# A change to a kernel

A Trainium2 kernel in raw Bass. Each change is traced through the code before it is run; then its result is given, and at the end why.

## The inputs

From the reference program:

~~~python
D_MODEL = 1024
BATCH = 1
SEQ = 256
DEPTH = 1
CHUNK = 64
EPS = 1e-6
A_HEADS = 8
A_DK = 128
A_DV = 128
A_QK = A_HEADS * A_DK
A_V = A_HEADS * A_DV
CONV_W = 4
CONV_CH = 2 * A_QK + A_V
B_HEADS = 8
B_DK = 128
B_DV = 128
B_K = B_HEADS * B_DK
B_V = B_HEADS * B_DV
IN_SPLITS = (A_QK, A_QK, A_V, A_HEADS, A_HEADS, A_V, B_K, B_V, B_K, B_V, D_MODEL, D_MODEL)
IN_WIDTH = 3 * A_QK + 2 * A_V + 2 * A_HEADS + 2 * B_K + 2 * B_V + 2 * D_MODEL
N_KEYS = 128
N_EXPERTS = N_KEYS * N_KEYS
P_HEADS = 8
P_DKEY = 256
P_DHALF = P_DKEY // 2
P_TOPK = 16
P_TOKEN_BLOCK = 128
DEPTH_2 = 2
N_MIXERS = 2
N_POOL_LAYERS = (DEPTH_2 + 1) // 2
N_ATTN_LAYERS = DEPTH_2 // 2
ALPHA = (2.0 * DEPTH_2) ** 0.25
BETA = (8.0 * DEPTH_2) ** -0.25
LN_EPS = 1e-5
POOL_WINDOWS = (2, 4, 8, 16)
N_GROUPS = len(POOL_WINDOWS)
GROUP_W = D_MODEL // N_GROUPS
HEAD_DIM = 64
N_HEADS = D_MODEL // (2 * HEAD_DIM)
V_DIM = 2 * HEAD_DIM
D_ATTN = N_HEADS * V_DIM
Q_BLOCK = 128
NUM_BUCKETS = 32
def setup_inputs(seed=0):
    out = dict(first_inputs(seed))
    for name, value in second_inputs(seed + 1).items():
        if name != "x":
            out[name + "_2"] = value
    return out
def setup_inputs(seed=0):
    import zlib
    import numpy as np
    out = dict(_drawn_inputs(seed))
    spreads = {}
    factors = {'a_onorm': 3.794,
     'b_lower_bound': 4.545,
     'b_onorm': 3.921,
     'final_norm': 2.739,
     'pool_scale_2': 8.0,
     'subln_g_2': 8.0}
    for name, (base, spread) in spreads.items():
        noise = np.random.default_rng([zlib.crc32(name.encode()), seed]).standard_normal(out[name].shape)
        drawn = base * np.exp(spread * noise) if base else spread * noise
        out[name] = jnp.asarray(drawn.astype(out[name].dtype))
    for name, factor in factors.items():
        out[name] = (out[name] * factor).astype(out[name].dtype)
    return out
~~~

## The kernel

This version passes the check below. Parts that the changes do not touch are left out, as marked.

~~~python
from contextlib import ExitStack
import numpy as np
import concourse.bass as bass
from concourse import mybir
F32 = mybir.dt.float32
I32 = mybir.dt.int32
U32 = mybir.dt.uint32
ALU = mybir.AluOpType
ACT = mybir.ActivationFunctionType
AX_X = mybir.AxisListType.X
P = 128
D = 1024
# ... lines 13 to 21 left out
TOPK = 16
P_HEADS = 8
SLOTS = P_HEADS * TOPK
# ... lines 25 to 39 left out
WEIGHTS = [("conv", 6), ("a_gate", 2), ("b_f", 2), ("b_i", 2), ("b_q", 2), ("b_gate", 2), ("g_a", 2),
           ("g_b", 2), ("branch_a", 2), ("branch_b", 2), ("w_out", 2), ("w_pq", 4),
           ("ff0", FF_PANELS), ("down0", DOWN_PANELS), ("qk", 4), ("v", 2), ("w_o", 2),
           ("ff1", FF_PANELS), ("down1", DOWN_PANELS)]
BY_TILE = ("branch_a", "branch_b", "w_out", "w_pq")
_at = [x for x, _ in WEIGHTS].index(BY_TILE[0])
_one = WEIGHTS[_at:_at + len(BY_TILE)]
PLAN = (WEIGHTS[:_at] + [(f"{x}.{m}", n) for m in range(TILES) for x, n in _one]
# ... lines 48 to 54 left out
FIRST, N_PANELS = first_of(PLAN)
IN_WALL, WALL_PANELS = first_of(WEIGHTS)
COUNT = dict(PLAN)
WALL_AT = [IN_WALL[x.split(".")[0]] + q for x, n in PLAN for q in range(n)]
HALF_AT = {}
for _name, _n in PLAN:
    HALF_AT[_name] = sum(n for x, n in PLAN if FIRST[x] < FIRST[_name]
# ... lines 62 to 105 left out
        self.sem = ctx.enter_context(nc.semaphore(name))
# ... lines 107 to 111 left out
        self.sem = ctx.enter_context(nc.semaphore(name))
# ... lines 113 to 140 left out
class Core:
    def __init__(self, nc, ctx, dram):
        self.nc, self.dram = nc, dram
        self.sb = lambda name, shape, dt=F32: ctx.enter_context(nc.sbuf_tensor(name, shape, dt))
        self.panels = self.sb("panels", [P, 2, PANEL])
# ... lines 146 to 156 left out
        self.panel_done = sig("panel_done")
# ... lines 158 to 219 left out
    def part(self, m, n):
        return self.area(PARTS * D * m + D * n, HEADS, P)
    def row(self, m, n):
        return self.area(PARTS * D * m + D * n, D)
    def stream(self, sp, name, less=0):
        first, n = FIRST[name] + 2, min(COUNT[name], N_PANELS - FIRST[name] - 2) - less
        wall = self.dram["wall"]
        at = WALL_AT[first:first + max(n, 0)]
        if n // 2 > 1 and at == list(range(at[0], at[0] + n)):
            pair = wall[at[0]:at[0] + n // 2 * 2].rearrange("(g s) p n -> g s p n", s=2)
            with sp.Fori(0, n // 2) as i:
                for par in range(2):
                    slot = (first + par) % 2
                    sp.wait_ge(self.panel_done.sem, 2 * i + (first + par - 1))
# ... lines 234 to 238 left out
        for q in range(loaded, n):
            slot = (first + q) % 2
            sp.wait_ge(self.panel_done.sem, first + q - 1)
            sp.dma_start(self.panels[:, slot, :], wall[at[q]]).then_inc(self.panel_loaded[slot].sem, 16)
    def restart(self, sp, name):
        for q in range(2):
            at = FIRST[name] + q
            sp.dma_start(self.panels[:, at % 2, :], self.dram["wall"][WALL_AT[at]])\
              .then_inc(self.panel_loaded[at % 2].sem, 16)
    def wait_panel(self, pe, name, i, par):
        first = FIRST[name]
# ... lines 250 to 252 left out
    def products(self, pe, name, actT, channel_major):
        first = FIRST[name]
        base = list(self.bank_uses)
        def body(i, par):
            slot = self.wait_panel(pe, name, i, par)
            w = self.panels[:, slot, :].rearrange("p (k n) -> p k n", k=KC)
            for j in range(2):
# ... lines 260 to 271 left out
                mm.then_inc((self.half_done if j == 0 else self.panel_done).sem, 1)
        pairs(pe, COUNT[name], body)
        self._used(name)
    def _used(self, name):
        first = FIRST[name]
        for q in range(COUNT[name]):
            for j in range(2):
                self.bank_uses[2 * ((first + q) % 2) + j] += 1
    def product_beside(self, pe, n):
# ... lines 281 to 296 left out
        mm.then_inc((self.half_done if j == 0 else self.panel_done).sem, 1)
    def read_beside(self, act, n):
        name, q, j = BESIDE[n]
        bank = 2 * ((FIRST[name] + q) % 2) + j
        done = self.half_done if j == 0 else self.panel_done
        act.wait_ge(done.sem, (HALF_AT[name] if j == 0 else FIRST[name]) + q + 1)
# ... lines 303 to 311 left out
    def product_of_tile(self, pe, name, q, actT, channel_major):
# ... lines 313 to 326 left out
        mm.then_inc(self.panel_done.sem, 1)
    def products_of_tile(self, pe, name, actT, channel_major):
        for q in range(COUNT[name]):
            self.product_of_tile(pe, name, q, actT, channel_major)
    def evacuate(self, eng, name, read, halves=(0, 1)):
        first = FIRST[name]
        def body(i, par):
            slot = (first + par) % 2
            for j in halves:
                done = self.half_done if j == 0 else self.panel_done
# ... lines 337 to 339 left out
        pairs(eng, COUNT[name], body)
# ... lines 341 to 496 left out
def project(c):
# ... lines 498 to 502 left out
    with nc.Block() as block:
# ... lines 504 to 512 left out
            sp.dma_start(c.area(LOW_0, D), c.dram["rows"][ROW["b_low0"]]).then_inc(c.loaded.sem, 16)
            sp.dma_start(c.area(LOW_1, D), c.dram["rows"][ROW["b_low1"]]).then_inc(c.loaded.sem, 16)
# ... lines 515 to 542 left out
        def _(dve):
            dve.memset(raw[:, :, 0:3], 0.0).then_inc(c.next("zeros"), 1)
            def conv(i, par):
                slot = (FIRST["conv"] + par) % 2
# ... lines 547 to 560 left out
                                                               op0=ALU.mult, op1=ALU.add)
                            ins.then_inc(c.dve_chain.next(), 1)
            with dve.Fori(0, COUNT["conv"] // 2) as i:
                c.dve_chain.begin(i, 4 * 2 * CONV_W)
                for par in range(2):
                    conv(i, par)
            c.dve_chain.end(COUNT["conv"] // 2)
            dve.wait_ge(*c.dve_chain.made())
            dve.memset(c.small[:, 700:701], 0.0).then_inc(c.next("conv"), 1)
            dve.wait_ge(*c.loaded.count(128))
    c.loaded.base += 128
    c.end_stage()
class Units:
    def __init__(self, c, names):
        self.c, self.names = c, list(names)
        self.at = {x: i for i, x in enumerate(self.names)}
        assert len(self.at) == len(self.names)
        self.n = 0
    def bank(self, name):
        return 4 + 2 * (self.at[name] % 2)
    def view(self, name, groups=HEADS):
        b = self.bank(name)
        return self.c.ps[:, b:b + 2, :].rearrange("p b (g n) -> p (b g) n", g=groups // 2)
    def emptied(self, name):
        assert self.names[self.n] == name, (name, self.names[self.n])
        u = self.at[name]
        return self.c.pair_read[u % 2].count(u // 2)
    def filled(self):
        u, self.n = self.n, self.n + 1
        return self.c.pair_full[u % 2].sem
    def full(self, name):
        u = self.at[name]
        return self.c.pair_full[u % 2].count(u // 2 + 1)
    def freed(self, name):
        return self.c.pair_read[self.at[name] % 2].sem
    def read_out(self, name):
        u = self.at[name]
        return self.c.pair_read[u % 2].count(u // 2 + 1)
    def close(self):
        n = len(self.names)
        assert self.n == n, (self.n, n)
        for p in range(2):
            self.c.pair_full[p].base += (n + 1 - p) // 2
            self.c.pair_read[p].base += (n + 1 - p) // 2
def norm_gate_act(c, act, o, stat, squared, turn_no):
    act.activation(squared, o, ACT.Square).then_inc(c.next("o_squares"), 1)
    act.wait_ge(*c.count("o_mean", turn_no))
    act.activation(stat[:, 16:24], stat[:, 8:16], ACT.Sqrt).then_inc(c.next("o_root"), 1)
def norm_gate_dve(c, dve, o, gate, which, stat, squared, turn_no, eps=EPS, done=None):
    def step(ins):
        ins.then_inc(c.dve_chain.next(), 1)
        dve.wait_ge(*c.dve_chain.made())
    dve.wait_ge(*c.count("o_squares", turn_no))
    step(dve.tensor_reduce(stat[:, 0:8], squared, AX_X, ALU.add))
    dve.tensor_scalar(stat[:, 8:16], stat[:, 0:8], 1.0 / DH, eps, ALU.mult, ALU.add).then_inc(c.next("o_mean"), 1)
    step(dve.tensor_tensor(o, o, spread(c.onorm[:, which, :], HEADS), ALU.mult))
    dve.wait_ge(*c.count("o_root", turn_no))
    step(dve.reciprocal(stat[:, 24:32], stat[:, 16:24]))
    step(dve.tensor_tensor(o, o, along(stat[:, 24:32], DH), ALU.mult))
    if gate is not None:
        dve.tensor_tensor(gate, gate, o, ALU.mult).then_inc(c.next(done), 1)
def gated_norm_scalar(c, act, of, m, o, stat, squared):
    act.activation(squared, o, ACT.Square).then_inc(c.up(f"{of}_squares"), 1)
    act.wait_ge(*c.at(f"{of}_mean", m))
    act.activation(stat[:, 16:24], stat[:, 8:16], ACT.Sqrt).then_inc(c.up(f"{of}_root"), 1)
def gated_norm_vector(c, dve, of, m, o, gate, which, stat, squared):
    def step(ins):
        ins.then_inc(c.dve_chain.next(), 1)
        dve.wait_ge(*c.dve_chain.made())
    dve.wait_ge(*c.at(f"{of}_squares", m))
    step(dve.tensor_reduce(stat[:, 0:8], squared, AX_X, ALU.add))
    dve.tensor_scalar(stat[:, 8:16], stat[:, 0:8], 1.0 / DH, EPS, ALU.mult, ALU.add)\
       .then_inc(c.up(f"{of}_mean"), 1)
    step(dve.tensor_tensor(o, o, spread(c.onorm[:, which, :], HEADS), ALU.mult))
    step(dve.tensor_tensor(gate, gate, o, ALU.mult))
    dve.wait_ge(*c.at(f"{of}_root", m))
    step(dve.reciprocal(stat[:, 24:32], stat[:, 16:24]))
    dve.tensor_tensor(gate, gate, along(stat[:, 24:32], DH), ALU.mult).then_inc(c.up(f"{of}_done"), 1)
GROUP = 2
ADD_EVERY = 4
# ... lines 641 to 650 stand in the diff
        nc = c.nc
        self.c = c
        self.diags = [c.row(0, DIAGS)[:, P * n:P * (n + 1)] for n in range(DIAG_RING)]
        self.experts, self.gates, self.dots_at, self.weights = (
            c.area(KEPT + 256 * n, TILES, SLOTS) for n in range(4))
        sem = lambda name: ctx.enter_context(nc.semaphore(name))
        self.dotted, self.added, self.summed = sem("row_dotted"), sem("row_added"), sem("row_summed")
        self.gelu_made, self.weight_made, self.diag_made = sem("gelu_made"), sem("weight_made"), sem("diag_made")
        flat = c.panels.rearrange("p s n -> p (s n)")
        in_panels = [flat[:, UV * n:UV * (n + 1)] for n in range(4)]
        in_tile0 = [c.area(UV * n, UV) for n in range(4)]
        in_tile1 = [c.area(PARTS * D + D + UV * n, UV) for n in range(3)]
        in_scratch = [c.area(SCRATCH + UV * n, UV) for n in range(6)]
        self.bufs = in_panels + in_tile0 + in_tile1 + in_scratch
        self.row_in = [sem(f"row_in{n}") for n in range(len(self.bufs))]
        self.panel_bufs, end = range(4), 2 * SLOTS
        self.spans = {n: [(0, PANELS_UNTIL), (SLOTS, end)] for n in self.panel_bufs}
        self.spans.update({n: [(CHOICE_FREE, end)] for n in range(4, 7)})
        self.spans.update({7: [(0, end)], 8: [(DELTA_FREE, end)], 9: [(PARTS_FROM, end)], 10: [(PARTS_FROM, end)]})
        self.spans.update({n: [(SLOTS + CHOICE_FREE, end)] for n in range(11, 14)})
        self.spans.update({14: [(DELTA_FREE, end)], 15: [(DELTA_FREE, end)], 16: [(0, end)]})
        self.place()
        self.at_engine = {"pool": 0, "dve": 0, "act": 0, "pe": 0}
    def place(self):
        last = {n: n - len(self.bufs) for n in range(len(self.bufs))}
        turns = [0] * len(self.bufs)
        self.buf_of, self.before, self.turn = [], [], []
        for r in range(2 * SLOTS):
            if r == PANELS_UNTIL:
                self.panel_slots = [last[n] for n in self.panel_bufs]
            free = [n for n in last if any(a <= r < b for a, b in self.spans[n])]
            n = min(free, key=last.get)
            self.buf_of.append(n)
            self.before.append(last[n])
            last[n] = r
            turns[n] += 1
            self.turn.append(turns[n])
    def of_pe(self, r):
        return r - -(-r // ADD_EVERY)
    def wait_used(self, eng, r):
        if r % ADD_EVERY == 0:
            eng.wait_ge(self.added, r // ADD_EVERY + 1)
        else:
            eng.wait_ge(self.summed, self.of_pe(r) + 1)
    def gpsimd(self, pool):
        for r in range(2 * SLOTS):
            m, q = divmod(r, SLOTS)
            if q % QUARTER == 0:
# ... lines 699 to 706 stand in the diff
                pool.wait_ge(*self.c.at("hgrn_done", 1))
            if self.before[r] >= 0:
                self.wait_used(pool, self.before[r])
            pool.indirect_dma_start(
                out=self.bufs[self.buf_of[r]], out_offset=None, in_=self.c.dram["expert_uv"],
                in_offset=bass.IndirectOffsetOnAxis(ap=self.experts[:, m, q:q + 1].bitcast(U32), axis=0),
            ).then_inc(self.row_in[self.buf_of[r]], 16)
    def vector(self, dve):
        for r in range(2 * SLOTS + BEHIND):
            if r < 2 * SLOTS:
                self.dot(dve, r)
            if r >= BEHIND and (r - BEHIND) % ADD_EVERY == 0:
                self.add(dve, r - BEHIND)
            yield r + 1
    def dot(self, dve, r):
        m, q = divmod(r, SLOTS)
        u = self.bufs[self.buf_of[r]][:, 0:D]
        dve.wait_ge(self.row_in[self.buf_of[r]], 16 * self.turn[r])
        dve.scalar_tensor_tensor(out=u, in0=u, scalar=1.0, in1=self.c.row(m, H2), op0=ALU.mult, op1=ALU.mult,
                                 accum_out=self.dots_at[:, m, q:q + 1]).then_inc(self.dotted, 1)
    def add(self, dve, r):
        m, q = divmod(r, SLOTS)
        v = self.bufs[self.buf_of[r]][:, D:UV].rearrange("p (a b) -> p a b", b=P)
        y = self.y(m)
        dve.wait_ge(self.weight_made, r + 1)
        if q == 0:
            dve.wait_ge(self.c.panel_done.sem, FIRST[f"w_pq.{m}"] + COUNT[f"w_pq.{m}"])
            ins = dve.tensor_scalar(y, v, self.weights[:, m, q:q + 1], None, ALU.mult)
        else:
            dve.wait_ge(self.added, r // ADD_EVERY)
            ins = dve.scalar_tensor_tensor(out=y, in0=v, scalar=self.weights[:, m, q:q + 1], in1=y,
                                           op0=ALU.mult, op1=ALU.add)
        ins.then_inc(self.added, 1)
    def y(self, m):
        return self.c.xT[:, :, m * P:(m + 1) * P]
    def scalar(self, act):
        for r in range(2 * SLOTS + BEHIND):
            if r % GROUP == GROUP - 1 and r < 2 * SLOTS:
                m, q = divmod(r + 1 - GROUP, SLOTS)
                if q % QUARTER == 0:
                    act.wait_ge(*self.c.at("gates_made", m, q // QUARTER + 1))
                self.weigh(act, r + 1 - GROUP)
            yield r + 1
    def weigh(self, act, first):
        m, q = divmod(first, SLOTS)
        act.wait_ge(self.dotted, first + GROUP)
        hidden = self.dots_at[:, m, q:q + GROUP]
        act.activation(hidden, hidden, ACT.Gelu).then_inc(self.gelu_made, 1)
        act.wait_ge(self.gelu_made, first // GROUP + 1)
        for k in range(GROUP):
            act.activation(self.weights[:, m, q + k:q + k + 1], self.gates[:, m, q + k:q + k + 1], ACT.Copy,
                           scale=self.dots_at[:, m, q + k:q + k + 1]).then_inc(self.weight_made, 1)
        for k in range(GROUP):
            r = first + k
            if r % ADD_EVERY == 0:
                continue
            act.wait_ge(self.weight_made, r + 1)
            if self.of_pe(r) >= DIAG_RING:
                act.wait_ge(self.summed, self.of_pe(r) + 1 - DIAG_RING)
            act.activation(self.diags[self.of_pe(r) % DIAG_RING], self.c.mat("ident"), ACT.Copy,
                           scale=self.weights[:, m, q + k:q + k + 1]).then_inc(self.diag_made, 1)
    def tensor(self, pe):
        for r in range(2 * SLOTS + BEHIND):
            if r >= BEHIND and (r - BEHIND) % ADD_EVERY:
                self.sum(pe, r - BEHIND)
            yield r + 1
    def sum(self, pe, r):
        m, q = divmod(r, SLOTS)
        v = self.bufs[self.buf_of[r]][:, D:UV]
        banks = [1 - m, 3 - m]
        if q == 1:
            for b in banks:
                pe.wait_ge(self.c.bank_read[b].sem, self.c.bank_uses[b])
        pe.wait_ge(self.diag_made, self.of_pe(r) + 1)
        for half, b in enumerate(banks):
            mm = pe.matmul(self.c.ps[:, b, :], self.diags[self.of_pe(r) % DIAG_RING],
                           v[:, half * HALF:(half + 1) * HALF], start=(q == 1), stop=(q == SLOTS - 1))
        mm.then_inc(self.summed, 1)
def finish_vector(c, dve):
    rows = c.experts
    for m in range(TILES):
        end = (m + 1) * SLOTS
# ... lines 789 to 806 left out
CHOOSE_UNITS = {f"scores{j}": [f"scores{j}"] for j in range(4)}
# ... lines 808 to 819 left out
        self.S = slot(STATE_A)
# ... lines 821 to 986 left out
    ones, ident, after = c.mat("ones"), c.mat("ident"), c.mat("after")
# ... lines 988 to 1089 left out
        self.S = slot(STATE_B)
# ... lines 1091 to 1101 left out
    act.activation(t.k_t, t.f, ACT.Copy, scale=-1.0, bias=1.0).then_inc(c.up("k_b"), 1)
# ... lines 1103 to 1227 left out
        pe.wait_ge(*un.emptied(name(f"o.{ch}")))
        for h in range(HEADS):
            out = un.view(name(f"o.{ch}"))[:, h, :]
            pe.matmul(out, t.q_dec[:, h, :], t.S[:, h, :], start=True, stop=False)
            mm = pe.matmul(out, t.a_qk[r, h, :], t.v[r, h, :], start=False, stop=True)
        mm.then_inc(un.filled(), 1)
        heads(f"s.{ch}", lambda h: t.k_dec[r, h, :], lambda h: t.v[r, h, :])
        yield f"os{ch}"
        pe.wait_ge(*un.read_out(name(f"s.{ch}")))
    yield "gate"
class Tile:
    def __init__(self, c, m):
        base = SCRATCH if m else 0
        slot = lambda n, *shape: c.area(base + D * n, *shape)
        self.o_a, self.o_b, self.g_a, self.g_b = (c.row(m, a) for a in (GATE_A, GATE_B, MIX_A, MIX_B))
        self.aT, self.bT, self.mixT = (slot(n, KC, P) for n in (1, 2, 3))
        self.norm_row, self.squared = slot(4, D), slot(5, D)
        self.h2, self.x = c.row(m, H2), c.x[:, m, :]
        self.h2T = c.xT[:, :, m * P:(m + 1) * P]
        self.stat = c.small[:, 400 + 4 * m:404 + 4 * m]
        at = lambda n, *shape: c.area(base + 512 * n, *shape)
        self.qT = [at(n, 4, P) for n in (0, 1)]
        self.scores = [at(n, 4, N_KEYS) for n in (2, 3)]
        self.keys = slot(2, 2 * P_HEADS, N_KEYS)
        self.left, self.cand = at(8, 4, N_KEYS), at(9, 2, TOPK * TOPK)
        self.cand_left, self.hot = at(10, 2, TOPK * TOPK), at(8, 2, TOPK, TOPK)
        tops = base + 512 * 11
        self.top, self.best = c.area(tops, 4, TOPK), c.area(tops + 128, 2, TOPK)
        self.top_at, self.best_at = c.area(tops + 64, 4, TOPK), c.area(tops + 160, 2, TOPK)
        self.half_at = [c.area(tops + 192 + 32 * n, 2, TOPK) for n in range(2)]
        self.named = [c.area(tops + 256 + 32 * n, 2, TOPK) for n in range(2)]
        self.top_key = c.area(tops + 320, 4, TOPK)
        self.iota, self.total = c.small[:, IOTA:IOTA + TOPK], c.small[:, 408 + 8 * m:416 + 8 * m]
        self.experts = c.area(KEPT, TILES, SLOTS)[:, m]
        self.gates = c.area(KEPT + 256, TILES, P_HEADS, TOPK)[:, m]
        self.first = FIRST[f"branch_a.{m}"]
        self.names = [f"{x}.{m}" for x in ("branch_a", "branch_b", "w_out")]
        self.pq = f"w_pq.{m}"
        self.un = lambda name: f"choose{m}.{name}"
def tile_tensor(c, m, pe):
    t, un = Tile(c, m), c.un
    pe.wait_ge(*c.at("delta_done", m))
    turn_tile(c, pe, t.o_a)
    yield "turn_a"
    pe.wait_ge(*c.at("hgrn_done", m))
    turn_tile(c, pe, t.o_b)
    turned_b = [(b, c.bank_uses[b]) for b in (0, 2)]
    yield "turn_b"
    c.products_of_tile(pe, t.names[0], t.aT, channel_major=False)
    yield "a"
    for b, n in turned_b:
        pe.wait_ge(c.bank_read[b].sem, n)
    c.products_of_tile(pe, t.names[1], t.bT, channel_major=False)
    c.uses_at[f"mix.{m}"] = list(c.bank_uses)
    yield "b"
    pe.wait_ge(*c.at("mix", m))
    turn_tile(c, pe, t.g_a)
    yield "mix"
    wait_turned_tile_read(c, pe)
    c.products_of_tile(pe, t.names[2], t.mixT, channel_major=False)
    c.uses_at[f"out.{m}"] = list(c.bank_uses)
    yield "out"
    pe.wait_ge(*c.at("h2", m))
    turn_tile(c, pe, t.h2)
    yield "norm"
    wait_turned_tile_read(c, pe)
    pq_at = {}
    def project(j):
        c.product_of_tile(pe, t.pq, j, t.h2T, channel_major=True)
        bank = 2 * ((FIRST[t.pq] + j) % 2)
        pq_at[j] = bank, c.bank_uses[bank]
        if j == 3:
            c.uses_at[f"pq.{m}"] = list(c.bank_uses)
    def score(j):
        x = t.un(f"scores{j}")
        if j == 0:
            pe.wait_ge(*c.keys_loaded.count(16 * (m + 1)))
        bank, n = pq_at[j]
        pe.wait_ge(c.bank_read[bank].sem, n)
        pe.wait_ge(*un.emptied(x))
# ... lines 1308 to 1321 stand in the diff
        yield f"best{j}"
        yield f"name{j}"
def tile_scalar(c, m, act):
    t, un = Tile(c, m), c.un
    if m:
        act.wait_ge(*c.at("hgrn_done", m))
    yield "turn_a"
    if m == 0:
        act.wait_ge(*c.at("hgrn_done", m))
    read_turned_tile(c, act, t.aT, 4 * m)
    yield "turn_b"
    read_turned_tile(c, act, t.bT, 4 * m + 1)
    yield "a"
    yield "b"
    read_turned_tile(c, act, t.mixT, 4 * m + 2)
    yield "mix"
    yield "out"
    for b in (0, 2):
        act.wait_ge(c.bank_read[b].sem, c.uses_at[f"out.{m}"][b])
    act.activation(t.squared, t.x, ACT.Square, accum_out=t.stat[:, 0:1]).then_inc(c.up("x_squares"), 1)
    act.wait_ge(*c.at("x_mean", m))
    act.activation(t.stat[:, 2:3], t.stat[:, 1:2], ACT.Sqrt).then_inc(c.up("x_root"), 1)
    read_turned_tile(c, act, t.h2T, 4 * m + 3)
    yield "norm"
    def project(j):
        act.wait_ge(c.panel_done.sem, FIRST[t.pq] + j + 1)
        bank = 2 * ((FIRST[t.pq] + j) % 2)
        if j >= 2:
            act.wait_ge(*un.full(t.un(f"scores{j - 2}")))
        act.activation(t.qT[j % 2], c.ps[:, bank, :].rearrange("p (k t) -> p k t", k=4),
                       ACT.Copy).then_inc(c.bank_read[bank].sem, 1)
    def score(j):
        x = t.un(f"scores{j}")
        act.wait_ge(*un.full(x))
# ... lines 1356 to 1369 stand in the diff
        act.wait_ge(*c.at("best_less_max", m, j + 1))
        gates = t.gates[:, 2 * j:2 * j + 2, :]
        act.activation(gates, gates, ACT.Exp).then_inc(c.up("gate_exp"), 1)
        yield f"best{j}"
        yield f"name{j}"
def tile_vector(c, m, dve):
    t, un, chain = Tile(c, m), c.un, c.dve_chain
    def step(ins):
        ins.then_inc(chain.next(), 1)
        dve.wait_ge(*chain.made())
    yield "turn_a"
    yield "turn_b"
    for n, gate in enumerate((t.g_a, t.g_b)):
        for q in range(2):
            dve.wait_ge(c.panel_done.sem, t.first + 2 * n + q + 1)
            bank = 2 * ((t.first + q) % 2)
            at = gate[:, q * HALF:(q + 1) * HALF]
            dve.tensor_tensor(at, at, c.ps[:, bank, :], ALU.mult).then_inc(c.bank_read[bank].sem, 1)
        if n == 0:
            yield "a"
    for b in (0, 2):
        dve.wait_ge(c.bank_read[b].sem, c.uses_at[f"mix.{m}"][b])
    dve.tensor_tensor(t.g_a, t.g_a, t.g_b, ALU.add).then_inc(c.up("mix"), 1)
    yield "b"
    yield "mix"
    for q in range(2):
        dve.wait_ge(c.panel_done.sem, t.first + 4 + q + 1)
        bank = 2 * ((t.first + q) % 2)
        at = c.x[:, m, q * HALF:(q + 1) * HALF]
        dve.tensor_tensor(at, at, c.ps[:, bank, :], ALU.add).then_inc(c.bank_read[bank].sem, 1)
    yield "out"
    dve.wait_ge(*c.at("x_squares", m))
    dve.tensor_scalar(t.stat[:, 1:2], t.stat[:, 0:1], 1.0 / D, EPS, ALU.mult, ALU.add).then_inc(c.up("x_mean"), 1)
    dve.wait_ge(*c.at("x_root", m))
    step(dve.reciprocal(t.stat[:, 3:4], t.stat[:, 2:3]))
    dve.wait_ge(*c.norm_row_loaded.count(16 * (m + 1)))
# ... lines 1406 to 1413 stand in the diff
            dve.max(top[:, g, 0:8], values[:, g, :]).then_inc(chain.next(), 1)
        dve.wait_ge(*chain.made())
        for g in range(groups):
            dve.match_replace(left[:, g, :], top[:, g, 0:8], values[:, g, :], LOWEST).then_inc(chain.next(), 1)
            dve.max_index(at[:, g, 0:8], top[:, g, 0:8], values[:, g, :]).then_inc(chain.next(), 1)
        dve.wait_ge(*chain.made())
        for g in range(groups):
            dve.max(top[:, g, 8:16], left[:, g, :]).then_inc(chain.next(), 1)
        dve.wait_ge(*chain.made())
        for g in range(groups):
            dve.max_index(at[:, g, 8:16], top[:, g, 8:16], left[:, g, :]).then_inc(chain.next(), 1)
        dve.wait_ge(*chain.made())
    pairs_of = t.top.rearrange("p (h s) k -> p h s k", s=2)
    keys_of = t.top_key.rearrange("p (h s) k -> p h s k", s=2)
    shape = [P, 2, TOPK, TOPK]
# ... lines 1429 to 1436 stand in the diff
        top16(t.scores[j % 2], t.left, t.top, t.top_at, 4)
        step(dve.tensor_tensor(t.cand.rearrange("p h (a b) -> p h a b", a=TOPK),
                               pairs_of[:, :, 0, :].unsqueeze(3).broadcast_to(shape),
                               pairs_of[:, :, 1, :].unsqueeze(2).broadcast_to(shape), ALU.add))
        yield f"top{j}"
        top16(t.cand, t.cand_left, t.best, t.best_at, 2)
        dve.tensor_tensor(gates, t.best, t.best[:, :, 0:1].broadcast_to([P, 2, TOPK]),
                          ALU.subtract).then_inc(c.up("best_less_max"), 1)
        yield f"best{j}"
        dve.tensor_scalar(halves[0], where, 4, None, ALU.logical_shift_right).then_inc(chain.next(), 1)
        dve.tensor_scalar(halves[1], where, TOPK - 1, None, ALU.bitwise_and).then_inc(chain.next(), 1)
        step(dve.tensor_copy(t.top_key, t.top_at.bitcast(U32)))
        for n in range(2):
            dve.tensor_copy(t.half_at[n], halves[n]).then_inc(chain.next(), 1)
        dve.wait_ge(*chain.made())
        for n in range(2):
            spot = t.half_at[n].unsqueeze(3).broadcast_to(shape)
            lists = keys_of[:, :, n, :].unsqueeze(2).broadcast_to(shape)
            step(dve.tensor_tensor(t.hot, spot, t.iota.unsqueeze(1).unsqueeze(1).broadcast_to(shape),
                                   ALU.is_equal))
            step(dve.tensor_tensor(t.hot, t.hot, lists, ALU.mult))
            step(dve.tensor_reduce(t.named[n], t.hot, AX_X, ALU.add))
        step(dve.scalar_tensor_tensor(out=t.named[0], in0=t.named[0], scalar=float(N_KEYS), in1=t.named[1],
                                      op0=ALU.mult, op1=ALU.add))
        dve.tensor_copy(t.experts[:, QUARTER * j:QUARTER * (j + 1)].bitcast(U32),
                        t.named[0].rearrange("p h k -> p (h k)")).then_inc(c.up("experts_named"), 1)
        dve.wait_ge(*c.at("gate_exp", m, j + 1))
        step(dve.tensor_reduce(total, gates, AX_X, ALU.add))
        step(dve.reciprocal(total, total))
        dve.wait_ge(*c.at("experts_named", m, j + 1))
        dve.tensor_tensor(gates, gates, along(total, TOPK), ALU.mult).then_inc(c.up("gates_made"), 1)
        yield f"name{j}"
def beside_tensor(c, pe):
    for n in range(len(BESIDE)):
        c.product_beside(pe, n)
        if BESIDE[n][1:] == (1, 1):
            c.uses_at[BESIDE[n][0]] = list(c.bank_uses)
        yield n
def beside_scalar(c, act):
    for n in range(len(BESIDE)):
        c.read_beside(act, n)
        yield n
def mixers_sync(c, sp):
    rows = c.experts
    for name in ("b_f", "b_i", "b_q", "b_gate", "g_a", "g_b"):
        c.stream(sp, name)
    for m in range(TILES):
        t = Tile(c, m)
        if m:
            for r in rows.panel_slots:
                rows.wait_used(sp, r)
            c.restart(sp, t.names[0])
        sp.wait_ge(*c.at("hgrn_done", m))
        sp.dma_start(t.norm_row, c.dram["rows"][ROW["norm2"]]).then_inc(c.norm_row_loaded.sem, 16)
        for name in t.names:
            c.stream(sp, name)
        sp.wait_ge(c.panel_done.sem, FIRST[t.pq])
        sp.dma_start(t.keys, c.dram["sub_keys"]).then_inc(c.keys_loaded.sem, 16)
        c.stream(sp, t.pq, less=2)
    sp.wait_ge(*c.at("delta_done", 1))
    c.load_ahead(sp, c.area(FINAL_G, D), c.dram["rows"][ROW["final_norm"]])
def mixers_order():
    order, slots = [], [0]
    def part(of, *stops):
        for stop in stops:
            order.append((of, stop))
    def rows(n, most=SLOTS):
        n = min(n, most - slots[0])
        if n > 0:
            slots[0] += n
            order.append(("rows", slots[0]))
    beside = iter(range(len(BESIDE)))
    def panel(n=1):
        for _ in range(n):
            order.append(("beside", next(beside)))
    panel()
    part("delta0", "norm")
    panel()
    part("delta0", "turn")
    part("delta0", "decay")
    panel()
    part("delta0", "kk")
    panel()
    part("hgrn0", "f")
    part("delta0", "P0", "XY0")
    panel()
    for l in range(1, LEVELS):
        part("delta0", f"P{l}")
        panel()
        part("delta0", f"XY{l}")
        panel()
    part("delta0", "uw")
    panel()
    for ch in range(2):
        part("delta0", f"ws{ch}", f"os{ch}")
    panel()
    part("delta0", "gate")
    part("hgrn0", "k_t")
    part("delta1", "norm")
    panel()
    part("hgrn0", "span0")
    part("delta1", "turn")
    part("hgrn0", "a0")
    part("delta1", "decay", "kk")
    panel()
    for l in range(1, LEVELS):
        part("hgrn0", f"span{l}")
        panel()
        part("hgrn0", f"a{l}")
    part("hgrn0", "ends")
    part("tile0", "turn_a")
    part("hgrn0", "os0", "os1")
    part("delta1", "P0", "XY0")
    part("hgrn0", "gate")
    part("delta1", "P1")
    part("tile0", "turn_b", "a")
    part("delta1", "XY1")
    part("tile0", "b")
    part("delta1", "P2")
    part("tile0", "mix")
    part("delta1", "XY2")
    part("tile0", "out")
# ... lines 1559 to 1578 stand in the diff
    part("hgrn1", "span0")
    rows(3)
    part("hgrn1", "a0")
    rows(3)
    for l in range(1, LEVELS):
        part("hgrn1", f"span{l}")
        rows(3)
        part("hgrn1", f"a{l}")
        rows(3)
    part("hgrn1", "ends")
    rows(3)
    for ch in range(2):
        part("hgrn1", f"os{ch}")
        rows(3)
    part("hgrn1", "gate")
    rows(3)
    part("tile1", "turn_a")
    rows(3)
    part("tile1", "turn_b")
    rows(PANELS_UNTIL + 4 - slots[0])
    part("tile1", "a")
    rows(4)
    part("tile1", "b")
    rows(4)
    part("tile1", "mix")
    rows(2)
    part("tile1", "out")
    rows(4)
    part("tile1", "norm")
    rows(2)
    part("tile1", "pq0", "scores0")
# ... lines 1610 to 1615 stand in the diff
        part("tile1", f"best{j}")
        rows(2)
# ... lines 1618 to 1624 stand in the diff
    rows(2 * SLOTS, 2 * SLOTS + BEHIND)
    part("finish", 1)
    return order
def units_in(order):
    units = []
    for of, stop in order:
        table = {"delta": DELTA_UNITS, "hgrn": HGRN_UNITS, "tile": CHOOSE_UNITS}.get(of[:-1], {})
        units += [f"{'choose' if of.startswith('tile') else of[:-1]}{of[-1]}.{x}" for x in table.get(stop, [])]
    return units
def walk(order, programs):
    for of, stop in order:
        if of in programs:
            for reached in programs[of]:
                if reached == stop:
                    break
            else:
                raise AssertionError((of, stop))
def mixers(c):
    nc, order = c.nc, mixers_order()
    c.un = Units(c, units_in(order))
    with nc.Block() as block:
        @block.tensor
        def _(pe):
            programs = {"rows": c.experts.tensor(pe), "beside": beside_tensor(c, pe)}
            for m in range(TILES):
                programs.update({f"delta{m}": delta_tensor(c, m, pe), f"hgrn{m}": hgrn_tensor(c, m, pe),
                                 f"tile{m}": tile_tensor(c, m, pe)})
            walk(order, programs)
        @block.sync
        def _(sp):
            mixers_sync(c, sp)
        @block.gpsimd
        def _(pool):
            c.experts.gpsimd(pool)
        @block.scalar
        def _(act):
            programs = {"rows": c.experts.scalar(act), "beside": beside_scalar(c, act)}
            for m in range(TILES):
                programs.update({f"delta{m}": delta_scalar(c, m, act), f"hgrn{m}": hgrn_scalar(c, m, act),
                                 f"tile{m}": tile_scalar(c, m, act)})
            walk(order, programs)
        @block.vector
        def _(dve):
            programs = {"rows": c.experts.vector(dve), "finish": finish_vector(c, dve)}
            for m in range(TILES):
                programs.update({f"delta{m}": delta_vector(c, m, dve), f"hgrn{m}": hgrn_vector(c, m, dve),
                                 f"tile{m}": tile_vector(c, m, dve)})
            walk(order, programs)
    c.un.close()
    c.turned.base += 16
    for name, n in c.risen.items():
        assert n == TILES * PER_TILE.get(name, 1) or n == 1, (name, n)
def pooling(c):
    nc = c.nc
    mats = c.area(POOL_AT, TILES * len(WINDOWS), T)
    w = c.area(POOL_AT + 8 * T, 2 * len(WINDOWS), 2 * P)
    scale, pooled = c.area(POOL_AT + 8 * T + 16 * P, D), c.area(6 * D, KC, T)
    mixed = c.area(8 * D, TILES, D)
    with nc.Block() as block:
        @block.sync
        def _(sp):
            c.restart(sp, "ff0")
            c.load_norm_rows(sp, "mix0")
        @block.tensor
        def _(pe):
            pe.wait_ge(c.pool_loaded.sem, 48)
            for n in range(KC):
                for m in range(TILES):
                    mm = pe.matmul(c.ps[:, n // 2, (n % 2) * T:(n % 2 + 1) * T], c.x[:, m, n * P:(n + 1) * P],
                                   mats[:, m * len(WINDOWS) + n // 2, :], start=(m == 0), stop=(m == TILES - 1))
                if n % 2:
                    mm.then_inc(c.next("pooled"), 1)
            for m in range(TILES):
                for g in range(len(WINDOWS)):
                    pe.wait_ge(*c.count("pooled_read", g + 1))
                    for k in range(2):
                        mm = pe.matmul(c.ps[:, 4 + 2 * m + g // 2, (g % 2) * T:(g % 2 + 1) * T],
                                       pooled[:, 2 * g + k, m * P:(m + 1) * P], w[:, 2 * g + k, :],
                                       start=(k == 0), stop=(k == 1))
                mm.then_inc(c.next("mixed"), 1)
# ... lines 1705 to 1722 left out
def feed_forward(c, i):
# ... lines 1724 to 1727 left out
    uses, first = list(c.bank_uses), FIRST[up]
    with nc.Block() as block:
# ... lines 1730 to 1735 left out
        def _(pe):
            c.products(pe, up, c.xT, channel_major=True)
            for n in range(FF_T):
# ... lines 1739 to 1750 left out
                if n % 4 == 3 or n == FF_T - 1:
                    mm.then_inc(c.panel_done.sem, 1)
# ... lines 1753 to 1759 left out
        def _(dve):
# ... lines 1761 to 1765 left out
            dve.wait_ge(c.panel_done.sem, FIRST[down] + COUNT[down])
# ... lines 1767 to 1772 left out
def attention(c):
# ... lines 1774 to 1789 left out
    with nc.Block() as block:
# ... lines 1791 to 1839 left out
        def _(act):
# ... lines 1841 to 1846 left out
            for m in range(TILES):
                act.wait_ge(*c.count("s_less_top", m + 1))
                act.activation(s[m], s[m], ACT.Exp).then_inc(c.next("p"), 1)
                for j in range(2):
                    done, at = (c.half_done, HALF_AT["v"]) if j == 0 else (c.panel_done, FIRST["v"])
                    act.wait_ge(done.sem, at + m + 1)
                    bank = 2 * ((FIRST["v"] + m) % 2) + j
# ... lines 1854 to 1918 left out
def build(nc, dram, out):
    with ExitStack() as ctx:
# ... lines 1921 to 1923 left out
        project(c)
# ... lines 1925 to 1937 left out
def laid_out(inputs):
# ... lines 1939 to 1943 left out
    wall += [panel_columns(a[n][0]) for n in ("w_branch_a", "w_branch_b", "w_out", "w_pq")]
# ... lines 1945 to 1957 left out
    rows = [a["b_lower_bound"][0], a["b_lower_bound"][1], a["norm2"][0], a["final_norm"], a["pool_scale_2"][0]]
# ... lines 1959 to 1996 left out
~~~

## The check

Each version is built for the chip and then run in the instruction-level simulator with its race detector on. The run must end, and the outputs must be finite and agree with the reference within bounds. A version can fail by a data race, a semaphore race, a deadlock, NaN or inf, wrong values, a read of memory that it has not written, or a refusal by the build. The simulator fills memory that was never written with NaN and refuses most reads of bytes that still belong to an earlier tile.

## Change 1, to the kernel above

~~~diff
--- before.py
+++ after.py
@@ -641,10 +641,10 @@
 DIAG_RING = 8
 BEHIND = 3
 UV = 2 * D
-PANELS_UNTIL = 64
-PARTS_FROM = 64
+PANELS_UNTIL = 72
+PARTS_FROM = 72
 CHOICE_FREE = 40
-DELTA_FREE = 0
+DELTA_FREE = 26
 QUARTER = SLOTS // 4
 class Experts:
     def __init__(self, c, ctx):
@@ -699,8 +699,8 @@
                 pool.wait_ge(*self.c.at("experts_named", m, q // QUARTER + 1))
             if q == CHOICE_FREE:
                 pool.wait_ge(*self.c.at("experts_named", m, 4))
-            if r == SLOTS:
-                pool.wait_ge(self.c.panel_done.sem, FIRST["w_pq.1"] + COUNT["w_pq.1"])
+            if q == 0:
+                pool.wait_ge(self.c.panel_done.sem, FIRST[f"w_pq.{m}"] + COUNT[f"w_pq.{m}"])
             if r == DELTA_FREE:
                 pool.wait_ge(*self.c.at("delta_done", 1))
             if r == PARTS_FROM:
@@ -1308,14 +1308,14 @@
         for k in range(4):
             mm = pe.matmul(un.view(x)[:, k, :], t.qT[j % 2][:, k, :], t.keys[:, 4 * j + k, :], start=True, stop=True)
         mm.then_inc(un.filled(), 1)
-    project(0)
-    yield "pq0"
-    score(0)
-    yield "scores0"
     for j in range(4):
-        if j < 3:
-            project(j + 1)
-            yield f"pq{j + 1}"
+        project(j)
+        yield f"pq{j}"
+        if j < 2:
+            score(j)
+            yield f"scores{j}"
+    for j in range(4):
+        if j in (1, 2):
             score(j + 1)
             yield f"scores{j + 1}"
         yield f"top{j}"
@@ -1356,14 +1356,14 @@
         if j >= 2:
             act.wait_ge(*c.at("best_less_max", m, j - 1))
         act.activation(t.scores[j % 2], un.view(x)[:, 0:4, :], ACT.Copy).then_inc(un.freed(x), 1)
-    project(0)
-    yield "pq0"
-    score(0)
-    yield "scores0"
     for j in range(4):
-        if j < 3:
-            project(j + 1)
-            yield f"pq{j + 1}"
+        project(j)
+        yield f"pq{j}"
+        if j < 2:
+            score(j)
+            yield f"scores{j}"
+    for j in range(4):
+        if j in (1, 2):
             score(j + 1)
             yield f"scores{j + 1}"
         yield f"top{j}"
@@ -1406,8 +1406,10 @@
     dve.scalar_tensor_tensor(out=t.h2, in0=t.x, scalar=t.stat[:, 3:4], in1=t.norm_row,
                              op0=ALU.mult, op1=ALU.mult).then_inc(c.up("h2"), 1)
     yield "norm"
-    yield "pq0"
-    yield "scores0"
+    for j in range(4):
+        yield f"pq{j}"
+        if j < 2:
+            yield f"scores{j}"
     def top16(values, left, top, at, groups):
         at = at.bitcast(U32)
         for g in range(groups):
@@ -1429,8 +1431,7 @@
     where = t.best_at.bitcast(U32)
     halves = [x.bitcast(U32) for x in t.named]
     for j in range(4):
-        if j < 3:
-            yield f"pq{j + 1}"
+        if j in (1, 2):
             yield f"scores{j + 1}"
         gates, total = t.gates[:, 2 * j:2 * j + 2, :], t.total[:, 2 * j:2 * j + 2]
         dve.wait_ge(*un.read_out(t.un(f"scores{j}")))
@@ -1559,20 +1560,24 @@
     part("delta1", "P3")
     part("tile0", "norm")
     part("delta1", "XY3")
-    part("tile0", "pq0", "scores0", "pq1", "scores1", "top0")
+    part("tile0", "pq0", "scores0", "pq1", "scores1", "pq2", "pq3", "top0")
     part("delta1", "P4")
     part("tile0", "best0")
     part("delta1", "XY4")
-    part("tile0", "name0", "pq2", "scores2")
+    part("tile0", "name0", "scores2")
     part("delta1", "P5")
-    part("tile0", "top1", "best1", "name1", "pq3", "scores3")
+    part("tile0", "top1", "best1", "name1", "scores3")
     part("delta1", "XY5", "uw")
+    rows(5)
     part("tile0", "top2")
     part("delta1", "ws0", "os0")
+    rows(3)
     part("tile0", "best2", "name2")
     part("delta1", "ws1", "os1")
+    rows(5)
     part("tile0", "top3")
     part("delta1", "gate")
+    rows(4)
     part("tile0", "best3", "name3")
     part("hgrn1", "f", "k_t")
     rows(4)
@@ -1610,6 +1615,10 @@
     rows(2)
     part("tile1", "pq1", "scores1")
     rows(2)
+    part("tile1", "pq2")
+    rows(2)
+    part("tile1", "pq3")
+    rows(2)
     for j in range(4):
         part("tile1", f"top{j}")
         rows(2)
@@ -1618,7 +1627,7 @@
         part("tile1", f"name{j}")
         rows(1)
         if j < 2:
-            part("tile1", f"pq{j + 2}", f"scores{j + 2}")
+            part("tile1", f"scores{j + 2}")
             rows(1)
     rows(SLOTS + 8 - slots[0], SLOTS + 8)
     part("finish", 0)
~~~

### Trace

1. The diff in order.
- Constants: `PANELS_UNTIL` and `PARTS_FROM` 64 to 72, `DELTA_FREE` 0 to 26. These move the spans of the row buffers and the pool waits.
- `gpsimd`: the `panel_done` wait for `w_pq` now stands at q == 0 of both tiles, not only at r == 128.
- `tile_tensor`: pq0, scores0, pq1, scores1, pq2, pq3 come first; scores2 and scores3 come in the second loop. Touches banks 0 and 2, `qT`, and the `choose` units.
- `tile_scalar`, `tile_vector`: the same stops.
- `mixers_order`: the tile0 stops move, and rows(5), (3), (5), (4) are added inside delta1. Tile1's pq2 and pq3 stops move ahead of its loop, with rows(2) after each.

2. Do the stops match the generators? Each yields pq0, scores0, pq1, scores1, pq2, pq3, then top0, best0, name0, scores2, top1, best1, name1, scores3, top2 and on. Tile0's order is `"pq0", "scores0", "pq1", "scores1", "pq2", "pq3", "top0"`, best0, name0, scores2, top1, best1, name1, scores3, top2. Tile1's loop gives scores2 after name0 and scores3 after name1. `walk` meets every stop.

3. Does the unit sequence change? `CHOOSE_UNITS` lists only scores stops. For tile0, scores0 and scores1 stay between XY3 and P4, scores2 between XY4 and P5, scores3 between P5 and XY5. The added rows name no unit. The parity `self.at[name] % 2` and the asserted order in `emptied` are kept.

4. Can `qT` be overwritten early? ACT writes qT[0] for pq0, and PE reads it in score 0. For pq2, ACT waits `un.full(scores0)` before rewriting qT[0]. For pq3 it waits for scores1 before qT[1]. Scores2 then reads qT[0] and scores3 reads qT[1]; no fifth projection follows. PE's `score(j)` waits `bank_read[bank]` to reach the count saved in `pq_at[j]`, and ACT raises that with the write of that `qT`. Saving at project time keeps the right count although pq2 and pq3 follow.

5. PSUM banks of the projections: pq0 and pq2 share one of banks 0 and 2, pq1 and pq3 the other. ACT reads pq0 before scores0 and pq1 before scores1, so whatever read PE needs before pq2 or pq3 comes earlier in ACT's program. The body of `product_of_tile` is left out; its recycling wait is not printed, but it is the untouched helper that already ran all four in this bank order.

6. `scores[0]` is rewritten for j=2 after `best_less_max` count 1, which DVE raises after top16 has read scores 0. For j=3 count 2 covers scores 1. Both rises precede the ACT stop in the order, so there is neither overwrite nor cycle.

7. Rows start inside delta1. Pool at r=0 waits `experts_named` count 1 (name0) and `panel_done` at FIRST+4 of `w_pq.0`. PE passes pq3 before rows(5), so both are reachable. DVE's dot 0 follows. `QUARTER` is 32, so rows 0..16, and on to 31, need only name0's experts and gates. The second quarter is needed at r=32, after name3.

8. Which buffers serve r < 26? Spans open at 0 are buffers 0..3 (panels), 7 and 16. `last` starts at n-17, so the picks are 0,1,2,3,7,16, repeating every six. Row 6 into buffer 0 waits for row 0 to be used; row 0's add is in iteration 3, and dot 6 is in iteration 6. Row 25 reuses row 19's buffer, added or summed at iteration 22. The BEHIND lag of 3 fits inside six buffers.

9. Are the panels free at r=0? All panels of `w_pq.0` are consumed at the new wait, and `stream(..., less=2)` loads only pq2 and pq3, so no next panel is in flight. The line `if q == 0: pool.wait_ge(self.c.panel_done.sem, ...)` holds the early gather behind the reads of the pq weights.

10. Buffer 7 is area 6144..8192. Tile 0 ends its slots at 6D = 6144, and its top lists end at 5632+384 = 6016. No tile0 access reaches it through these slots and lists. Buffer 16 is SCRATCH+10D..12D, and is now written while delta1 runs. The delta class's slots are left out, so its freedom from them cannot be proved from printed lines. The spans do hold back 8, 14 and 15 under `DELTA_FREE` while leaving 7 and 16 at 0, a division that has an effect only when `DELTA_FREE` exceeds 0. That is consistent with delta1 living below 10D of scratch, though not proof.

11. At r=26 pool waits `delta_done` 1. Rows before delta1's gate total 5+3+5=13, so no engine needs row 26 before the gate. After it: 17, then 21 after hgrn1's k_t. Buffers 8, 14, 15 have the most negative `last` and are taken at 26, 27, 28, behind that wait on the same queue. No cycle.

12. PE sums for m=0 use banks 1 and 3. At q=1 they wait `bank_read` at `bank_uses`, both filled by the beside panels; the beside stops printed all stand before tile0. Delta units use banks 4..7, the projections 0 and 2. A matmul with start in bank 1 clears only that bank's bits, as the Trainium skill's PSUM page states, so delta's groups and pq products are untouched.

13. `y(0)` is `h2T` of tile 0. Row 0's add waits for `panel_done` of all `w_pq.0`, so PE has read it. `diags` lie in row(0, DIAGS); the mixing of tile 0 is over before norm, and the index is left out, with no tile0 row other than h2 still read at this point. Experts and gates of quarter 0 are ready; later quarters write other columns of KEPT.

14. Same-segment waits for rows: the pair (r-1, r) is weighed at odd r after dot r. Add or sum of r-3 needs the pair made by iteration r-2. Cuts at 5, 8, 13, 17 leave only an unweighed even row (4, 12, 16), whose use is three iterations later. Diag n waits for sum n-8, well behind.

15. The 72 boundary: six levels (span0..span5) give 21+3+3=27, +30=57, ends 60, os 66, gate 69, turn_a 72, turn_b then 76-72=4 more. Pool's r=72 wait on `hgrn_done` 1 comes after the gate, when rows 0..68 are asked. SP restarts panels once the last panel rows before 72 are used; row 71 is handled by iteration 74, and slot 76 is before tile1's a. Both constants move together.

16. Tile1: 80, 84, 86, 90, 92, 94, 96, 98, 100, then four rounds of 5 and two more rows make 122, below 128. `rows` is capped at 128, so m=1 sums in banks 0 and 2 begin only after pq3 and name3. The r=128 panel wait and the r=168 wait on `experts_named` count 4 are kept. `uses_at[f"pq.{m}"]` is still set at j == 3.

17. Weighing: the order has no cycle, the `qT` and panel hazards are closed by `un.full` and the new q == 0 wait. The riskiest new access is the gather into buffer 16 during delta1, a possible data race; the `DELTA_FREE` split leaves exactly 7 and 16 open, and 7 is clear of tile 0's slots and top lists. The forecast is a pass, with that race as the residual risk.

Verdict before the run: it passes the check (chance of passing: 82 in 100).

### Result

The version passed the check.

## Why change 1 passed

A near version failed with a data race:

~~~text
RaceCondition: Single-core race (core 0)
WRITE(panels) without proper synchronization with prior op READ(panels) which is PE instruction #1199, but this WRITE is only synchronized with PE instructions through #1198. The current op is SDMA packets on SWDGE queue 0 (qPoolDynamic) engines 0,1,2,3,4,5,6,7,8,9,10,11,12,13,14,15 (#0 on engine 0).
Prior Instruction I-2199 :  PE Matmult wait:S[bank_read0]>=20 out=[dt.float32@ps_set:[[4096, 128], [1, 128]]] in=[dt.float32@xT_set:[[2048, 128], [1, 128]], dt.float32@panels_set:[[8192, 128], [1, 128]]] start_tensor_calc=True stop_tensor_calc=False tile_size=(128, 128) tile_position=(0, 0) 
[cut]
~~~

From that version to this one (the hunks that bear on the fault; 6 others are left out):

~~~diff
--- before.py
+++ after.py
@@ -700,6 +700,6 @@
             if q == CHOICE_FREE:
                 pool.wait_ge(*self.c.at("experts_named", m, 4))
-            if r == SLOTS:
-                pool.wait_ge(self.c.panel_done.sem, FIRST["w_pq.1"] + COUNT["w_pq.1"])
+            if q == 0:
+                pool.wait_ge(self.c.panel_done.sem, FIRST[f"w_pq.{m}"] + COUNT[f"w_pq.{m}"])
             if r == DELTA_FREE:
                 pool.wait_ge(*self.c.at("delta_done", 1))
@@ -1309,12 +1309,12 @@
             mm = pe.matmul(un.view(x)[:, k, :], t.qT[j % 2][:, k, :], t.keys[:, 4 * j + k, :], start=True, stop=True)
         mm.then_inc(un.filled(), 1)
-    project(0)
-    yield "pq0"
-    score(0)
-    yield "scores0"
     for j in range(4):
-        if j < 3:
-            project(j + 1)
-            yield f"pq{j + 1}"
+        project(j)
+        yield f"pq{j}"
+        if j < 2:
+            score(j)
+            yield f"scores{j}"
+    for j in range(4):
+        if j in (1, 2):
             score(j + 1)
             yield f"scores{j + 1}"
@@ -1560,11 +1561,11 @@
     part("tile0", "norm")
     part("delta1", "XY3")
-    part("tile0", "pq0", "scores0", "pq1", "scores1", "top0")
+    part("tile0", "pq0", "scores0", "pq1", "scores1", "pq2", "pq3", "top0")
     part("delta1", "P4")
     part("tile0", "best0")
     part("delta1", "XY4")
-    part("tile0", "name0", "pq2", "scores2")
+    part("tile0", "name0", "scores2")
     part("delta1", "P5")
-    part("tile0", "top1", "best1", "name1", "pq3", "scores3")
+    part("tile0", "top1", "best1", "name1", "scores3")
     part("delta1", "XY5", "uw")
     rows(5)
~~~

The weakest place is the first gather into a panel buffer. `place` gives row 0 buffer 0, and `in_panels` lies in `c.panels`. The passing kernel had no panel wait at r == 0. `DELTA_FREE = 0` made pool wait for `delta_done` 1 there, which in the printed order follows tile 0's last projection.

With `DELTA_FREE = 26` that cover is gone, and in the near version `experts_named` count 1 does not cover the later panels. In the near version pq2 followed name0 and pq3 followed name1. Its message shows this: a SWDGE WRITE(panels) on qPoolDynamic, ordered with PE only through #1198, against #1199, a matmul reading `xT_set` and `panels_set` with start on. That is likely the first matmul of pq2; the message does not name the stage.

This version waits at `if q == 0:` for `panel_done` to reach `FIRST[f"w_pq.{m}"] + COUNT[f"w_pq.{m}"]`. `less=2` keeps the next tile's panels from being loaded behind it. PE issues pq3 before the first rows, so the wait can be met. The deciding rule, that a DMA write needs a semaphore path from PE's earlier read, comes from the message and the code.

The trace in hindsight. The forecast was right. Step 1 is loose in putting all four added `rows` calls inside delta1, since `rows(4)` stands after delta1's last stop, `gate`, as step 11 counts it. Step 9 decided it: it names the q == 0 wait and what an early gather would overwrite, as the near run then showed. Step 17 ranks buffer 16 as riskier than the panels. Recounts agree: six open buffers before r = 26, 13 rows before the gate, 76 rows at `turn_b`, 122 before the capped `rows`. Step 10 rested on left-out lines for delta1's slots, and its "No tile0 access reaches it" also needs the unprinted row indices. Steps 5 and 13 leaned on the unprinted body of `product_of_tile` and the `DIAGS` index. The pass settles the doubts on buffers 7 and 16, bank reuse and the diagonals for the simulator; on a chip they are not run.

To carry over. When a gather is started earlier by raising a threshold that carried a wait, list every buffer that wait also protected, and check that each is still ordered after its last reader, here by `panel_done` for the panels.
